# A change to a kernel

A Trainium2 kernel in raw Bass for eight cores. Each change is traced through the code before it is run; then its result is given, and at the end why.

## The inputs

From the reference program:

~~~python
D_MODEL = 1024
BATCH = 16
SEQ = 2048
DEPTH = 1
D_RNN = D_MODEL
H_R = 16
DH_R = D_RNN // H_R
RG_C = 8.0
CONV_W = 4
D_M = D_MODEL
H_M = 4
DH_M = D_M // H_M
CHUNK = 128
IN_SIZES = [D_RNN, D_RNN, D_M, D_M, D_M, H_M, H_M, D_MODEL, D_MODEL]
D_IN = sum(IN_SIZES)
EPS = 1e-6
def setup_inputs(seed: int = 0) -> dict:
    key = jax.random.key(seed)
    ks = jax.random.split(key, 24)
    L = DEPTH
    nrm = lambda k, shape, scale: jax.random.normal(k, shape, jnp.float32) * scale
    u = jax.random.uniform(ks[9], (L, D_RNN), jnp.float32, minval=0.9, maxval=0.999)
    s = u ** (1.0 / RG_C)
    rg_lambda = jnp.log(s) - jnp.log1p(-s)
    ml_b_f = jnp.broadcast_to(jnp.linspace(3.0, 6.0, H_M, dtype=jnp.float32), (L, H_M)) + nrm(ks[16], (L, H_M), 0.01)
    return {
        "x": nrm(ks[0], (BATCH, SEQ, D_MODEL), 1.0),
        "g_pre": 1.0 + nrm(ks[1], (L, D_MODEL), 0.05),
        "w_in": nrm(ks[2], (L, D_MODEL, D_IN), D_MODEL ** -0.5),
        "rg_conv_w": nrm(ks[3], (L, CONV_W, D_RNN), CONV_W ** -0.5),
        "rg_conv_b": nrm(ks[4], (L, D_RNN), 0.02),
        "rg_w_a": nrm(ks[5], (L, H_R, DH_R, DH_R), DH_R ** -0.5),
        "rg_b_a": nrm(ks[6], (L, D_RNN), 0.02),
        "rg_w_x": nrm(ks[7], (L, H_R, DH_R, DH_R), DH_R ** -0.5),
        "rg_b_x": nrm(ks[8], (L, D_RNN), 0.02),
        "rg_lambda": rg_lambda,
        "ml_conv_w": nrm(ks[10], (L, CONV_W, D_M), CONV_W ** -0.5),
        "ml_conv_b": nrm(ks[11], (L, D_M), 0.02),
        "ml_w_q": nrm(ks[12], (L, H_M, DH_M, DH_M), DH_M ** -0.5),
        "ml_w_k": nrm(ks[13], (L, H_M, DH_M, DH_M), DH_M ** -0.5),
        "ml_w_v": nrm(ks[14], (L, H_M, DH_M, DH_M), DH_M ** -0.5),
        "ml_b_i": nrm(ks[15], (L, H_M), 0.1),
        "ml_b_f": ml_b_f,
        "ml_norm_g": 1.0 + nrm(ks[17], (L, D_M), 0.05),
        "ml_skip": 1.0 + nrm(ks[18], (L, D_M), 0.05),
        "w_branch_r": nrm(ks[19], (L, D_RNN, D_MODEL), D_RNN ** -0.5),
        "w_branch_m": nrm(ks[20], (L, D_M, D_MODEL), D_M ** -0.5),
        "w_out": nrm(ks[21], (L, D_MODEL, D_MODEL), D_MODEL ** -0.5),
        "g_post": 1.0 + nrm(ks[22], (L, D_MODEL), 0.05),
    }
~~~

## The kernel

This version passes the check below. Parts that the changes do not touch are left out, as marked.

~~~python
import numpy as np
from contextlib import ExitStack
import concourse.bass as bass
import concourse.mybir as mybir
from concourse.bass_utils import run_bass_kernel_spmd
F32 = mybir.dt.float32
BF16 = mybir.dt.bfloat16
ALU = mybir.AluOpType
AF = mybir.ActivationFunctionType
D = 1024
KC = 8
T = 512
NSUB = 4
H = 4
EPS = 1e-6
NRING = 14
NYR = 12
NYM = 10
MATS = ("rx", "rz", "mx", "mz", "mo", "gr", "gm", "br", "bm", "wo")
PV_GPRE, PV_RCB, PV_RBA, PV_RBX, PV_LAM, PV_MCB, PV_MNG, PV_MSK = range(8)
PV_RCW = 8
PV_MCW = 12
NPV = 16
class Queue:
    def __init__(self, eng, ride):
        self.eng = eng
        self.ride = ride
        self.passed = {}
        self.held = None
    def wait_ge(self, sem, value):
        if value <= 0 or self.passed.get(sem.name, 0) >= value:
            return
        self.passed[sem.name] = value
        if self.held is not None:
            self.eng.wait_ge(*self.held)
        self.held = (sem, value)
        if not self.ride:
            self.stand()
    def stand(self):
        if self.held is not None:
            self.eng.wait_ge(*self.held)
            self.held = None
    def on(self, inst):
        if self.held is not None:
            inst._wait_ge(*self.held)
            self.held = None
        return inst
    def act(self, out, in_, func, **kw):
        if "accum_out" in kw:
            self.stand()
        return self.on(self.eng.activation(out, in_, func, **kw))
    def tt(self, out, a, b, op):
        return self.on(self.eng.tensor_tensor(out, a, b, op))
    def ts(self, out, a, s1, s2, op0, op1=None):
        if s2 is None:
            return self.on(self.eng.tensor_scalar(out, a, s1, None, op0))
        return self.on(self.eng.tensor_scalar(out, a, s1, s2, op0, op1))
    def stt(self, out, a, s, b, op0, op1):
        return self.on(self.eng.scalar_tensor_tensor(out, a, s, b, op0, op1))
    def scan(self, out, d0, d1, init, op0, op1):
        return self.on(self.eng.tensor_tensor_scan(out, d0, d1, init, op0, op1))
    def cp(self, out, in_):
        return self.on(self.eng.tensor_copy(out, in_))
    def memset(self, ap, val):
        return self.on(self.eng.memset(ap, val))
    def dma(self, out, in_, **kw):
        self.stand()
        return self.eng.dma_start(out=out, in_=in_, **kw)
def units_of(step, t, i, s):
    if step in ("MX", "MZ", "RX", "RZ"):
        return (step.lower(), 2 * i + s, 1)
    if step == "MO" and s == 0:
        return ("mo", 2 * i, 2)
    if step in ("GR", "GM", "BR", "BM"):
        return (step.lower(), i, 1)
    if step == "WO" and i % 2 == 0:
        return ("wo", 4 * s, 4)
    return None
def gap_steps(t, h, NT):
    gaps = [[] for _ in range(10)]
    if t > 0 and h < 2:
        merge = [(k, t - 1, d, 0) for d in range(4 * h, 4 * h + 4) for k in ("GR", "GM", "BR", "BM")]
        if h == 0:
            gaps[0].append(("GC", t, 0, 0))
            gaps[1].append(("GD", t, 0, 0))
            gaps[2].append(("GE", t, 0, 0))
        for gap, n in zip(gaps, (0, 0, 2, 2, 2, 2, 2, 2, 2, 2) if h == 0 else (2, 1, 1, 2, 2, 2, 2, 2, 2, 0)):
            for _ in range(n):
                gap.append(merge.pop(0))
    if h >= 2:
        a, b = 2 * (h - 2), 2 * (h - 2) + 1
        if t < NT - 1:
            n = t + 1
            gaps[0] += [("X1", n, 0, a)]
            gaps[1] += [("X2", n, 0, a)]
            gaps[3] += [("X3", n, 0, a)]
            gaps[4] += [("X1", n, 0, b)]
            gaps[5] += [("X2", n, 0, b)]
            gaps[7] += [("X3", n, 0, b)]
            if h == 3:
                gaps[8] += [("GA", n, 0, 0)]
                gaps[9] += [("GB", n, 0, 0), ("GB", n, 1, 0), ("GB", n, 2, 0)]
        if t > 0:
            p = t - 1
            gaps[5] += [("WO", p, a, 0)]
            gaps[6] += [("WO", p, a, 1), ("WM", p, a, 0)]
            gaps[7] += [("WO", p, b, 0), ("WY", p, a, 0)]
            gaps[8] += [("WO", p, b, 1), ("WM", p, b, 0)]
            gaps[9] += [("WY", p, b, 0)]
    return gaps
def period(t, h, prev, gaps):
    if prev:
        yield ("RS", *prev, 0)
        yield ("E0", *prev, 0)
    yield ("MX", t, h, 0)
    if prev:
        yield ("E1", *prev, 0)
    yield ("MX", t, h, 1)
    if prev:
        yield ("EH", *prev, 0)
    yield ("RX", t, h, 0)
    yield ("RX", t, h, 1)
    if prev:
        yield ("RB", *prev, 0)
        yield ("RB", *prev, 1)
    yield ("CV", t, h, 0)
    yield ("CV", t, h, 1)
    if t == 0:
        yield ("QW", t, h, 0)
    if prev:
        yield ("ET", *prev, 0)
    yield ("MZ", t, h, 0)
    yield ("RC", t, h, 0)
    yield ("MZ", t, h, 1)
    yield ("RC", t, h, 1)
    yield ("SC", t, h, 0)
    yield from gaps[0]
    yield ("QK", t, h, 0)
    yield from gaps[1]
    yield ("QK", t, h, 1)
    yield ("DM", t, h, 0)
    if prev:
        yield ("RZ", *prev, 0)
        yield ("RY", *prev, 0)
        yield ("RZ", *prev, 1)
        yield ("RY", *prev, 1)
    yield ("RG", t, h, 0)
    yield from gaps[2]
    yield ("RG", t, h, 1)
    yield ("DR", t, h, 0)
    yield ("RA", t, h, 0)
    yield ("KB", t, h, 0)
    yield ("VV", t, h, 0)
    yield from gaps[3]
    yield ("MO", t, h, 0)
    yield ("KB", t, h, 1)
    yield ("VV", t, h, 1)
    yield from gaps[4]
    yield ("MO", t, h, 1)
    yield ("LC", t, h, 0)
    yield ("L0", t, h, 0)
    yield from gaps[5]
    for s in range(1, NSUB):
        yield ("LC", t, h, s)
        yield ("L0", t, h, s)
        yield ("L2", t, h, s - 1)
        yield from gaps[5 + s]
    yield ("L2", t, h, 3)
    yield from gaps[9]
def steps(NT):
    for s in range(NSUB):
        yield ("X1", 0, 0, s)
# ... lines 173 to 213 left out
def build(NSEQ, S):
    NTILE = S // T
    NT = NSEQ * NTILE
    STEPS = list(steps(NT))
    nc = bass.Bass("TRN2", target_bir_lowering=False)
    es = ExitStack()
    def dram(name, shape, dt, kind):
        return nc.dram_tensor(name, list(shape), dt, kind=kind).ap()
    x_d = dram("x", [NSEQ * S, D], F32, "ExternalInput")
    wbig_d = dram("wbig", [40, 2, 128, KC, 128], F32, "ExternalInput")
    wqkv_d = dram("wqkv", [3, 128, 8, 256], F32, "ExternalInput")
    wgate_d = dram("wgate", [2, 128, 8, 128], F32, "ExternalInput")
    wif_d = dram("wif", [128, 8, 8], F32, "ExternalInput")
    pvec_d = dram("pvec", [128, NPV, 8], F32, "ExternalInput")
    bif_d = dram("bif", [4, 2], F32, "ExternalInput")
    gpost_d = dram("gpost", [1, D], F32, "ExternalInput")
    cid_d = dram("c_ident", [128, 128], F32, "ExternalInput")
    cmask_d = dram("c_mask", [128, 128], F32, "ExternalInput")
    out_d = dram("out", [NSEQ * S, D], F32, "ExternalOutput")
    wbf_d = dram("wbf", [40, 2, 128, KC, 128], BF16, "Internal")
    def sb(name, shape, dt=F32):
        return es.enter_context(nc.sbuf_tensor("s_" + name, list(shape), dt))
    ring = sb("ring", [128, NRING, KC, 128], BF16)
    xt = sb("xt", [128, 3, D])
    xs = sb("xs", [128, D], BF16)
    junk = sb("junk", [128, D], BF16)
    xnT = sb("xnT", [128, 2, KC, T], BF16)
    gpost_bc = sb("gpost_bc", [128, D])
    ident = sb("ident", [128, 128], BF16)
    ident32 = sb("ident32", [128, 128])
    maskT = sb("maskT", [128, 128])
    ones4 = sb("ones4", [4, 128])
    one1 = sb("one1", [4, 1])
    neghalf = sb("neghalf", [128, 4])
    eye4bc = sb("eye4bc", [4, 4, 4])
    pv = sb("pv", [128, NPV, 8])
    cv1 = sb("cv1", [128, 8])
    cvh = sb("cvh", [128, 8])
    hba = sb("hba", [128, 8])
    hbx = sb("hbx", [128, 8])
    ptmp = sb("ptmp", [128, 8])
    bif = sb("bif", [4, 2])
# ... lines 256 to 267 left out
    ss = sb("ss", [128, 4])
# ... lines 269 to 292 left out
    qT = sb("qT", [128, 2, T], BF16)
    kb = sb("kb", [128, NSUB, 256], BF16)
    wva = sb("wva", [128, NSUB, 260], BF16)
    to_ = sb("to_", [128, NSUB, 256])
    hn = sb("hn", [128, NSUB, 256], BF16)
    smT = sb("smT", [128, 2, 128], BF16)
    Cst = sb("Cst", [128, H + 1, 2, 260])
    Cbf = sb("Cbf", [128, 2, 2, 260], BF16)
    stats = sb("stats", [128, NSUB, 6])
    mv = sb("mv", [128, NSUB, 2])
    den = sb("den", [128, NSUB])
    epsv = sb("epsv", [128, NSUB])
    rs4 = sb("rs4", [128, NSUB])
    nmr = sb("nmr", [128, NSUB])
    trm = sb("trm", [128, 2, T])
    y1 = sb("y1", [128, T])
    y2 = sb("y2", [128, T])
    yT = sb("yT", [128, KC, T], BF16)
    obuf = sb("obuf", [128, D])
    ss2 = sb("ss2", [128, 2, 2])
    ms2 = sb("ms2", [128, 2])
    rs2 = sb("rs2", [128, 2])
    wqT = yT[:, 0:4, :].rearrange("p a (b c) -> p (a b) c", b=2)
    wkT = yT[:, 4:8, :].rearrange("p a (b c) -> p (a b) c", b=2)
    g_lf, g_B, g_A = trm[0:4, 0, :], y1[0:4, :], y2[0:4, :]
    ps = es.enter_context(nc.psum_tensor("ps", [128, 8, 512], F32))
    def bank(b):
        return ps[:, b, :]
    def bank_bf(b):
        return ps[:, b, :].bitcast(BF16)
    def sem(name):
        return es.enter_context(nc.semaphore(name))
    ld_const, ld_wif, ld_wa, ld_wx, ld_wq, ld_wk, ld_wv = [
        sem(n) for n in ("ld_const", "ld_wif", "ld_wa", "ld_wx", "ld_wq", "ld_wk", "ld_wv")]
    ld_ring = [sem("ld_ring%d" % i) for i in range(NRING)]
    st_ring = [sem("st_ring%d" % i) for i in range(NRING)]
    ld_cast = [sem("ld_cast%d" % i) for i in range(NRING)]
    ld_gpost = sem("ld_gpost")
    ld_x = [sem("ld_x0"), sem("ld_x1"), sem("ld_x2"), sem("ld_x3")]
    ld_res = [sem("ld_res0"), sem("ld_res1")]
    st_out = [sem("st_out0"), sem("st_out1")]
    pe_xT, pe_if, pe_gt, pe_rx, pe_ru, pe_rg, pe_rz = [
        sem(n) for n in ("pe_xT", "pe_if", "pe_gt", "pe_rx", "pe_ru", "pe_rg", "pe_rz")]
    pe_mx, pe_mc, pe_mz, pe_q, pe_qw, pe_kb, pe_vv, pe_mo = [
        sem(n) for n in ("pe_mx", "pe_mc", "pe_mz", "pe_q", "pe_qw", "pe_kb", "pe_vv", "pe_mo")]
    pe_dc, pe_p, pe_hT, pe_gr, pe_br, pe_gm, pe_bm, pe_wo = [
        sem(n) for n in ("pe_dc", "pe_p", "pe_hT", "pe_gr", "pe_br", "pe_gm", "pe_bm", "pe_wo")]
    a_pt, a_ss, a_xs, a_lf, a_ex, a_u, a_ti, a_a, a_sq, a_tz = [
        sem(n) for n in ("a_pt", "a_ss", "a_xs", "a_lf", "a_ex", "a_u", "a_ti", "a_a", "a_sq", "a_tz")]
# ... lines 342 to 349 left out
    v_y1, v_y2, v_yT, v_m2, v_ob = [sem(n) for n in ("v_y1", "v_y2", "v_yT", "v_m2", "v_ob")]
# ... lines 351 to 353 left out
    ROUND = (0, 1, 2, 3, 6)
    BANK_L = (4, 7)
    BANK_DC = 5
    groups = []
    for st, t, i, s in STEPS:
# ... lines 359 to 394 left out
        elif st == "GR":
            groups.append((("gr", t, i), [(a_tf, 16 * t + 2 * i + 1)]))
        elif st == "GM":
            groups.append((("gm", t, i), [(a_tf, 16 * t + 2 * i + 2)]))
        elif st == "BR":
            groups.append((("br", t, i), [(v_y1, 8 * t + i + 1)]))
        elif st == "BM":
            groups.append((("bm", t, i), [(v_y2, 8 * t + i + 1)]))
        elif st == "WO":
            groups.append((("wo", t, i, s), [(v_ob, 8 * t + 2 * i + s + 1)]))
    BANK = {key: ROUND[k % 5] for k, (key, _) in enumerate(groups)}
    EMPTIED = {key: (groups[k - 5][1] if k >= 5 else []) for k, (key, _) in enumerate(groups)}
    def used_up(st, t, i, s):
        g = 4 * t + i
        n = 2 * g + s
        return {"MX": (pe_mx, n + 1), "MZ": (pe_mz, n + 1), "RX": (pe_rx, n + 1), "RZ": (pe_rz, n + 1),
                "MO": (pe_mo, 2 * g + 2), "GR": (pe_gr, 8 * t + i + 1), "GM": (pe_gm, 8 * t + i + 1),
                "BR": (pe_br, 8 * t + i + 1), "BM": (pe_bm, 8 * t + i + 1),
                "WO": (pe_wo, 8 * t + 2 * (i + 1) + s + 1)}[st]
    LAST_STEP = {(st, t, i, s): x for x, (st, t, i, s) in enumerate(STEPS)}
    SLOT, LOADED, LOADS_AT, STORES_AT, STORED = {}, {}, {}, {}, {}
    pos, at = 0, -1
    held = [None] * NRING
    nfill = [0] * NRING
    ncast = [0] * NRING
    nstore = [0] * NRING
    for x, (st, t, i, s) in enumerate(STEPS):
        u = units_of(st, t, i, s)
        if u is None:
            continue
        kind, c, w = u
        first = (kind, c) not in STORED
        if pos % NRING + w > NRING:
            pos += NRING - pos % NRING
        slot = pos % NRING
        pos += w
        waits = []
        for k in range(slot, slot + w):
            if held[k] is not None:
                svs, last_use = held[k]
                at = max(at, last_use)
                waits += [sv for sv in svs if sv not in waits]
        if not first:
            waits += [STORED[kind, cc] for cc in range(c, c + w)]
        last = {"MO": ("MO", t, i, 1), "WO": ("WO", t, i + 1, s)}.get(st, (st, t, i, s))
        for k in range(slot, slot + w):
            done = [used_up(st, t, i, s)]
            if first:
                nstore[k] += 1
                STORED[kind, c + k - slot] = (st_ring[k], 16 * nstore[k])
                done.append((st_ring[k], 16 * nstore[k]))
            held[k] = (done, LAST_STEP[last])
        SLOT[st, t, i, s] = slot
        count = ncast if first else nfill
        count[slot] += w
        LOADED[st, t, i, s] = ((ld_cast if first else ld_ring)[slot], 16 * count[slot])
        if first:
            STORES_AT[x] = (st, t, i, s)
        where = at + 4 if first and at >= 0 else at
        assert where < x
        LOADS_AT.setdefault((where, first), []).append((st, t, i, s, waits))
    def slot_of(st, t, i, s):
        if st == "MO":
            s = 0
        elif st == "WO":
            i -= i % 2
        return SLOT[st, t, i, s]
    def loaded(st, t, i, s):
        if st == "MO":
            s = 0
        elif st == "WO":
            i -= i % 2
        return LOADED[st, t, i, s]
    def dsc(t, h, s):
        return dlt[:, t % 2, s * 4 + h:s * 4 + h + 1]
    def x_rows(k):
        if k < 4:
            return (xt[:, k, :] if k < 3 else obuf[:]), ld_x[k], 16
        return xt[:, 0, :], ld_x[0], 16 * (k - 2)
    def yr_slot(t, c):
        return (KC * t + c) % NYR
    def ym_slot(t, c):
        return (KC * t + c) % NYM
    def tensor_program(eng):
        q = Queue(eng, True)
        def mm(out, lhsT, rhs, start, stop):
            return q.on(eng.matmul(out, lhsT, rhs, start=start, stop=stop))
        def empty_bank(*key):
            for sem_, value in EMPTIED[key]:
                q.wait_ge(sem_, value)
            return bank(BANK[key])
        def proj(out, st, t, i, s, rhs):
            q.wait_ge(*loaded(st, t, i, s))
            w = ring[:, slot_of(st, t, i, s)]
            for k in range(KC):
                inst = mm(out, w[:, k, :], rhs(k), k == 0, k == KC - 1)
            return inst
        for st, t, i, s in STEPS:
            g = 4 * t + i
            n = 2 * g + s
            ns = 4 * g + s
            tsl = slice(s * 128, (s + 1) * 128)
            def xn(k, t=t):
                return xnT[:, t % 2, k, :]
            if st == "X3":
                q.wait_ge(v_set, 1)
                q.wait_ge(a_xs, 4 * t + s + 1)
                empty_bank("xT", t, s)
                b = bank_bf(BANK["xT", t, s])
                for k in range(KC):
                    inst = q.on(eng.transpose(b[:, k * 128:(k + 1) * 128], xs[:, k * 128:(k + 1) * 128], ident[:]))
                inst.then_inc(pe_xT, 1)
            elif st == "GA":
                q.wait_ge(ld_wif, 32)
                q.wait_ge(v_xnT, 4 * t + 4)
                b = empty_bank("gi", t)
                for k in range(KC):
                    inst = mm(b[0:36, :], wif[:, k, :], xn(k), k == 0, k == KC - 1)
                inst.then_inc(pe_if, 1)
            elif st == "GD":
                q.wait_ge(p_set, 2)
                q.wait_ge(v_set, 1)
# ... lines 517 to 637 left out
            elif st == "GM":
                proj(empty_bank("gm", t, i), st, t, i, s, xn).then_inc(pe_gm, 1)
            elif st == "BR":
                q.wait_ge(v_yr, 8 * t + 8)
                proj(empty_bank("br", t, i), st, t, i, s, lambda k, t=t: yrT[:, yr_slot(t, k), :]).then_inc(pe_br, 1)
            elif st == "BM":
                q.wait_ge(v_ym, 8 * t + 8)
                proj(empty_bank("bm", t, i), st, t, i, s, lambda k, t=t: ymT[:, ym_slot(t, k), :]).then_inc(pe_bm, 1)
            elif st == "WO":
                q.wait_ge(v_yT, 8 * t + 8)
                b = empty_bank("wo", t, i, s)
                q.wait_ge(*loaded(st, t, i, s))
# ... lines 650 to 653 left out
    def scalar_program(eng):
        q = Queue(eng, True)
        q.wait_ge(ld_const, 64)
        q.act(ptmp[:], pv[:, PV_LAM, :], AF.Exp, scale=-1.0).then_inc(a_pt, 1)
        q.wait_ge(a_pt, 1)
        q.act(ptmp[:], ptmp[:], AF.Ln, bias=1.0).then_inc(a_pt, 1)
        for st, t, i, s in STEPS:
            g = 4 * t + i
            n = 2 * g + s
            ns = 4 * g + s
            c = 2 * i + s
            if st == "X1":
                k = 4 * t + s
                xin, ld, value = x_rows(k)
                q.wait_ge(ld, value)
                q.wait_ge(v_ms, k - 3)
                q.wait_ge(a_ss, k)
                q.act(junk[:], xin, AF.Square, accum_out=ss[:, s:s + 1]).then_inc(a_ss, 1)
            elif st == "X2":
                k = 4 * t + s
                q.wait_ge(pe_xT, k)
                q.wait_ge(p_rstd, k + 1)
                q.act(xs[:], x_rows(k)[0], AF.Copy, scale=rstd[:, s:s + 1]).then_inc(a_xs, 1)
            elif st == "GA":
                q.wait_ge(pe_if, t + 1)
                q.wait_ge(v_set, 7)
                q.wait_ge(v_yT, 8 * t - 8)
                q.act(g_lf, bank(BANK["gi", t])[32:36, :], AF.Exp, bias=nbf[:, 0:1], scale=-1.0).then_inc(a_lf, 1)
                q.wait_ge(a_lf, 2 * t + 1)
                q.act(g_lf, g_lf, AF.Ln, bias=1.0).then_inc(a_lf, 1)
            elif st == "GC":
                q.wait_ge(v_g, 8 * (t + 1))
                q.wait_ge(v_rh, t)
                q.act(dl[:], dl0[:], AF.Exp).then_inc(a_ex, 1)
                q.act(g_A, g_A, AF.Exp).then_inc(a_ex, 1)
                q.act(g_B, g_B, AF.Exp, scale=-1.0).then_inc(a_ex, 1)
            elif st == "CV":
                q.wait_ge(pe_mc, n + 1)
                q.wait_ge(p_scm, n - 1)
                q.act(c32[:, s, :], bank(BANK["mc", n]), AF.Silu, bias=pv[:, PV_MCB, c:c + 1]).then_inc(a_c, 1)
                q.wait_ge(a_c, n + 1)
                q.act(cbf[:, s, :], c32[:, s, :], AF.Copy).then_inc(a_cb, 1)
            elif st == "MZ":
                q.wait_ge(pe_mz, n + 1)
                q.wait_ge(v_ym, n - 1)
                q.act(szm[:, s, :], bank(BANK["mz", n]), AF.Silu).then_inc(a_mz, 1)
            elif st == "QK":
                q.wait_ge(pe_q, n + 1)
                q.act(qT[:, s, :], bank(BANK["q", n]), AF.Copy).then_inc(a_q, 1)
            elif st == "VV":
                q.wait_ge(pe_vv, n + 1)
# ... lines 705 to 715 left out
            elif st == "LC":
# ... lines 717 to 725 left out
                q.wait_ge(v_wt, 2 * t + 2)
                q.act(Cbf[:, par, :, 0:257], Cst[:, hc, :, 0:257], AF.Copy, scale=dsc(t, i, s)).then_inc(a_C, 1)
            elif st == "EH":
                q.wait_ge(v_nm, g + 1)
# ... lines 730 to 733 left out
            elif st == "RC":
                q.wait_ge(pe_ru, n + 1)
                q.wait_ge(pe_rg, 2 * (n - 1))
                q.act(ubf[:, s, :], bank(BANK["ru", n]), AF.Identity, bias=pv[:, PV_RCB, c:c + 1]).then_inc(a_u, 1)
                q.wait_ge(v_b, n - 1)
                q.act(u32[:, s, :], bank(BANK["ru", n]), AF.Identity, bias=pv[:, PV_RCB, c:c + 1]).then_inc(a_u, 1)
            elif st == "RG":
                q.wait_ge(pe_rg, 2 * n + 1)
                q.act(tr[:, s, :], bank(BANK["ra", n]), AF.Tanh, bias=hba[:, c:c + 1], scale=0.5).then_inc(a_ti, 1)
                q.wait_ge(pe_rg, 2 * n + 2)
                q.wait_ge(v_u, n - 1)
                q.act(ti[:, s, :], bank(BANK["ri", n]), AF.Tanh, bias=hbx[:, c:c + 1], scale=0.5).then_inc(a_ti, 1)
            elif st == "RA":
                for p in range(2):
# ... lines 748 to 750 left out
                    q.wait_ge(v_hs, 2 * m - 3)
                    q.act(a_t[:, p, :], tr[:, p, :], AF.Exp, bias=cvh[:, cp:cp + 1], scale=cvh[:, cp:cp + 1]).then_inc(a_a, 1)
                    q.act(a2s[:, p, :], tr[:, p, :], AF.Exp, bias=cv1[:, cp:cp + 1], scale=cv1[:, cp:cp + 1]).then_inc(a_a, 1)
            elif st == "RS":
                for p in range(2):
                    q.wait_ge(a_a, 2 * (2 * g + p) + 2)
                    q.act(a2s[:, p, :], a2s[:, p, :], AF.Sqrt, bias=1.0, scale=-1.0).then_inc(a_sq, 1)
            elif st == "RZ":
                q.wait_ge(pe_rz, n + 1)
                q.wait_ge(v_yr, n - 1)
                q.act(tz[:, s, :], bank(BANK["rz", n]), AF.Tanh, scale=0.5).then_inc(a_tz, 1)
            elif st == "GR":
                q.wait_ge(pe_gr, 8 * t + i + 1)
                q.wait_ge(pe_gt, 2 * (t + 1) + 2 if t + 1 < NT else 0)
                q.wait_ge(v_y1, 8 * t + i)
                q.act(trm[:, 0, :], bank(BANK["gr", t, i]), AF.Tanh, scale=0.5).then_inc(a_tf, 1)
            elif st == "GM":
                q.wait_ge(pe_gm, 8 * t + i + 1)
                q.wait_ge(v_y2, 8 * t + i)
                q.act(trm[:, 1, :], bank(BANK["gm", t, i]), AF.Tanh, scale=0.5).then_inc(a_tf, 1)
            elif st == "WO":
                m = 8 * t + 2 * i + s
                q.wait_ge(pe_wo, m + 1)
                q.wait_ge(v_m2, 2 * (4 * t + i - 1))
                q.wait_ge(a_ss2, m)
                q.act(junk[:, 0:512], bank(BANK["wo", t, i, s]), AF.Square,
                      accum_out=ss2[:, i % 2, s:s + 1]).then_inc(a_ss2, 1)
    def vector_program(eng):
        q = Queue(eng, True)
        q.wait_ge(ld_const, 64)
        q.cp(ident[:], ident32[:]).then_inc(v_set, 1)
        for c in range(4):
            inst = q.cp(eye4bc[:, c, :], ident32[0:4, 0:4])
        inst.then_inc(v_set, 1)
        q.wait_ge(a_pt, 2)
        q.ts(cv1[:], ptmp[:], -8.0, None, ALU.mult).then_inc(v_set, 1)
        q.ts(cvh[:], ptmp[:], -4.0, None, ALU.mult).then_inc(v_set, 1)
        q.ts(hba[:], pv[:, PV_RBA, :], 0.5, None, ALU.mult).then_inc(v_set, 1)
        q.ts(hbx[:], pv[:, PV_RBX, :], 0.5, None, ALU.mult).then_inc(v_set, 1)
        q.ts(nbf[:], bif[:, 1:2], -1.0, None, ALU.mult).then_inc(v_set, 1)
        for st, t, i, s in STEPS:
            g = 4 * t + i
            n = 2 * g + s
            ns = 4 * g + s
            c = 2 * i + s
            seq, tl = divmod(t, NTILE)
            if st == "X1":
                q.wait_ge(a_ss, 4 * t + s + 1)
                q.wait_ge(p_rstd, 4 * t + s - 3)
                q.ts(ms[:, s:s + 1], ss[:, s:s + 1], 1.0 / D, EPS, ALU.mult, ALU.add).then_inc(v_ms, 1)
            elif st == "X3":
                q.wait_ge(pe_xT, 4 * t + s + 1)
                q.wait_ge(pe_gm, 8 * (t - 1))
                q.tt(xnT[:, t % 2, :, s * 128:(s + 1) * 128], bank_bf(BANK["xT", t, s]).rearrange("p (k t) -> p k t", k=KC),
                     pv[:, PV_GPRE, :].unsqueeze(2).to_broadcast([128, KC, 128]), ALU.mult).then_inc(v_xnT, 1)
            elif st == "GB" and i == 0:
                if tl == 0:
                    q.wait_ge(v_g, 8 * t)
                    q.memset(Bc[:], 0.0).then_inc(v_gst, 1)
                    q.memset(Gext[:, 0:1], 0.0).then_inc(v_gx, 1)
                else:
                    q.wait_ge(v_g, 8 * t)
                    q.cp(Gext[:, 0:1], Gext[:, 4:5]).then_inc(v_gx, 1)
                q.wait_ge(a_lf, 2 * t + 2)
                q.wait_ge(p_set, 2)
                q.wait_ge(v_gst, seq + 1)
                q.wait_ge(v_yT, 8 * t - 8)
                q.scan(g_B, one1[:, 0:1].to_broadcast([4, T]), g_lf, Bc[:, 0:1], ALU.mult, ALU.subtract).then_inc(v_g, 1)
                q.wait_ge(v_g, 8 * t + 1)
                q.cp(Bc[:], g_B[:, T - 1:T]).then_inc(v_g, 1)
                q.wait_ge(pe_if, t + 1)
                q.stt(g_A, bank(BANK["gi", t])[0:4, :], bif[:, 0:1], g_B, ALU.add, ALU.subtract).then_inc(v_g, 1)
            elif st == "GB" and i == 1:
                q.wait_ge(v_g, 8 * t + 3)
                q.wait_ge(v_gx, t + 1)
                q.scan(g_lf, g_A, g_A, Gext[:, 0:1], ALU.max, ALU.max).then_inc(v_g, 1)
                q.wait_ge(v_g, 8 * t + 4)
                q.cp(Gext[:, 1:5].unsqueeze(2), g_lf.rearrange("p (c t) -> p c t", t=128)[:, :, 127:128]).then_inc(v_g, 1)
            elif st == "GB":
                q.wait_ge(v_g, 8 * t + 5)
                q.wait_ge(a_ex, 3 * t)
                q.tt(dl0[:], Gext[:, 0:4], Gext[:, 1:5], ALU.subtract).then_inc(v_g, 1)
                Rb = Gext[:, 1:5].unsqueeze(2).to_broadcast([4, 4, 128])
                q.tt(g_A.rearrange("p (c t) -> p c t", t=128), g_A.rearrange("p (c t) -> p c t", t=128), Rb,
                     ALU.subtract).then_inc(v_g, 1)
                q.tt(g_B.rearrange("p (c t) -> p c t", t=128), g_B.rearrange("p (c t) -> p c t", t=128), Rb,
                     ALU.add).then_inc(v_g, 1)
            elif st == "GD":
                q.wait_ge(a_ex, 3 * t + 1)
                q.wait_ge(v_set, 2)
                q.wait_ge(pe_gt, 2 * t)
                q.tt(rhsd[:], dl[:].unsqueeze(2).to_broadcast([4, 4, 4]), eye4bc[:], ALU.mult).then_inc(v_rh, 1)
            elif st == "GE":
                b = bank(BANK["gt", t])
# ... lines 845 to 863 left out
            elif st == "KB":
                q.wait_ge(pe_kb, n + 1)
                q.cp(kb[:, 2 * s:2 * s + 2, :].rearrange("p a b -> p (a b)"), bank_bf(BANK["kb", n])[:, 0:512]).then_inc(v_kb, 1)
                if s == 0:
                    q.wait_ge(v_wt, 2 * t + 2)
# ... lines 869 to 871 left out
            elif st == "L0":
# ... lines 873 to 875 left out
                q.wait_ge(pe_p, ns - 1)
                q.tt(smT[:, s % 2, :], b[:, 0:128], maskT[:], ALU.mult).then_inc(v_sm, 1)
                q.wait_ge(v_C, 2 * ns)
                q.wait_ge(a_C, ns)
# ... lines 880 to 882 left out
                q.stt(Cst[:, hn_, :, 256], Cst[:, hc, :, 256], dsc(t, i, s),
                      b[:, 400:404].rearrange("p (k t) -> p k t", t=2)[:, :, 0], ALU.mult, ALU.add).then_inc(v_C, 1)
                q.stt(Cst[:, hn_, :, 0:256], Cst[:, hc, :, 0:256], dsc(t, i, s),
                      bank(BANK_DC).rearrange("p (k e) -> p k e", k=2), ALU.mult, ALU.add).then_inc(v_C, 1)
            elif st == "L2":
                Pv = bank(BANK_L[s % 2])[:, 128:385]
                q.wait_ge(pe_p, ns + 1)
                q.wait_ge(a_to, 2 * g + s // 2 + 1)
                q.stt(to_[:, s, :], to_[:, s, :], 1.0, Pv[:, 0:256], ALU.add, ALU.mult).then_inc(v_hm, 1)
                q.ts(den[:, s:s + 1], Pv[:, 256:257], -1.0, wtok[:, t % 2, s, 4 + i:5 + i], ALU.mult, ALU.max).then_inc(v_den, 1)
                q.wait_ge(v_den, 2 * ns + 1)
                q.tt(den[:, s:s + 1], den[:, s:s + 1], Pv[:, 256:257], ALU.max).then_inc(v_den, 1)
                q.wait_ge(v_hm, ns + 1)
                q.on(eng.bn_stats(stats[:, s, :], to_[:, s, :])).then_inc(v_bn, 1)
                q.wait_ge(v_bn, ns + 1)
                q.on(eng.bn_aggr(mv[:, s, :], stats[:, s, :])).then_inc(v_mv, 1)
            elif st == "E0":
                q.wait_ge(v_den, 8 * g + 8)
                q.wait_ge(p_rs, g)
                q.tt(epsv[:], den[:], den[:], ALU.mult).then_inc(v_ep, 1)
                q.wait_ge(v_ep, 2 * g + 1)
                q.wait_ge(v_mv, 4 * g + 4)
                q.stt(epsv[:], epsv[:], 4.0 * EPS, mv[:, :, 1], ALU.mult, ALU.add).then_inc(v_ep, 1)
            elif st == "E1":
                q.wait_ge(p_rs, g + 1)
                q.wait_ge(a_hn, 4 * g)
                q.stt(nmr[:], mv[:, :, 0], -1.0, rs4[:], ALU.mult, ALU.mult).then_inc(v_nm, 1)
            elif st == "ET":
                b = bank_bf(BANK["hT", g])
                for e in range(2):
# ... lines 913 to 916 left out
                    q.stt(scm[:, e, :], b[:, e * 512:(e + 1) * 512], pv[:, PV_MNG, ce:ce + 1], scm[:, e, :],
                          ALU.mult, ALU.add).then_inc(v_t1, 1)
                    q.wait_ge(v_t1, m + 1)
                    q.wait_ge(a_mz, m + 1)
                    q.wait_ge(pe_bm, 8 * ((8 * t + ce - NYM) // 8) + 8)
                    q.tt(ymT[:, ym_slot(t, ce), :], scm[:, e, :], szm[:, e, :], ALU.mult).then_inc(v_ym, 1)
            elif st == "RA":
                for p in range(2):
                    m = 2 * g + p
                    q.wait_ge(a_ti, 2 * m + 2)
                    q.wait_ge(a_u, 2 * m + 2)
                    q.stt(u32[:, p, :], ti[:, p, :], 1.0, u32[:, p, :], ALU.add, ALU.mult).then_inc(v_u, 1)
            elif st == "RB":
                q.wait_ge(a_sq, n + 1)
                q.wait_ge(v_u, n + 1)
                q.tt(a2s[:, s, :], a2s[:, s, :], u32[:, s, :], ALU.mult).then_inc(v_b, 1)
                q.wait_ge(v_b, n + 1)
                q.wait_ge(a_a, 2 * n + 2)
# ... lines 935 to 938 left out
                q.wait_ge(v_yr, n - 1)
                q.scan(hh[:, s, :], a_t[:, s, :], a2s[:, s, :], hst[:, c:c + 1], ALU.mult, ALU.add).then_inc(v_hs, 1)
                q.wait_ge(v_hs, 2 * n + 1)
                q.cp(hst[:, c:c + 1], hh[:, s, T - 1:T]).then_inc(v_hs, 1)
            elif st == "RY":
                q.wait_ge(a_tz, n + 1)
                q.wait_ge(v_hs, 2 * n + 2)
                q.stt(hh[:, s, :], bank(BANK["rz", n]), 0.25, hh[:, s, :], ALU.mult, ALU.mult).then_inc(v_hh, 1)
                q.wait_ge(v_hh, n + 1)
                q.wait_ge(pe_br, 8 * ((8 * t + c - NYR) // 8) + 8)
                q.stt(yrT[:, yr_slot(t, c), :], tz[:, s, :], 1.0, hh[:, s, :], ALU.add, ALU.mult).then_inc(v_yr, 1)
            elif st == "BR":
                m = 8 * t + i
                q.wait_ge(pe_br, m + 1)
                q.wait_ge(a_tf, 16 * t + 2 * i + 1)
                q.wait_ge(v_yT, m)
                q.stt(y1[:], trm[:, 0, :], 1.0, bank(BANK["br", t, i]), ALU.add, ALU.mult).then_inc(v_y1, 1)
            elif st == "BM":
                m = 8 * t + i
                q.wait_ge(pe_bm, m + 1)
                q.wait_ge(a_tf, 16 * t + 2 * i + 2)
                q.stt(y2[:], trm[:, 1, :], 1.0, bank(BANK["bm", t, i]), ALU.add, ALU.mult).then_inc(v_y2, 1)
                q.wait_ge(v_y1, m + 1)
                q.wait_ge(v_y2, m + 1)
                q.wait_ge(pe_wo, 8 * t)
                q.tt(yT[:, i, :], y1[:], y2[:], ALU.add).then_inc(v_yT, 1)
            elif st == "WM":
                k = 4 * t + i
                osl = i % 2
                q.wait_ge(a_ss2, 2 * k + 2)
                q.wait_ge(p_rs2, k - 1)
                q.tt(ms2[:, osl:osl + 1], ss2[:, osl, 0:1], ss2[:, osl, 1:2], ALU.add).then_inc(v_m2, 1)
                q.wait_ge(v_m2, 2 * k + 1)
                q.ts(ms2[:, osl:osl + 1], ms2[:, osl:osl + 1], 1.0 / D, 4.0 * EPS, ALU.mult, ALU.add).then_inc(v_m2, 1)
            elif st == "WY":
                k = 4 * t + i
                osl = i % 2
                q.wait_ge(ld_gpost, 16)
                q.wait_ge(p_rs2, k + 1)
                q.wait_ge(p_out, k)
                for hf in range(2):
                    q.stt(obuf[:, hf * 512:(hf + 1) * 512], bank(BANK["wo", t, i, hf]), rs2[:, osl:osl + 1],
                          gpost_bc[:, hf * 512:(hf + 1) * 512], ALU.mult, ALU.mult).then_inc(v_ob, 1)
    def gpsimd_program(eng):
        q = Queue(eng, True)
        def first_weights(st, t, i, s, waits):
            kind, c, w = units_of(st, t, i, s)
            for sem_, value in waits:
                q.wait_ge(sem_, value)
            slot = SLOT[st, t, i, s]
            for k in range(w):
                pair, half = divmod(c + k, 2)
                q.dma(ring[:, slot + k], wbig_d[4 * MATS.index(kind) + pair, half],
                      max_dma_last_dim=4096).then_inc(ld_cast[slot], 16)
# ... lines 993 to 1010 left out
        for x, (st, t, i, s) in enumerate(STEPS):
# ... lines 1012 to 1015 left out
            if st == "X1":
                k = 4 * t + s
                q.wait_ge(v_ms, k + 1)
                q.wait_ge(a_xs, k - 3)
                q.tt(rstd[:, s:s + 1], ms[:, s:s + 1], neghalf[:, 0:1], ALU.pow).then_inc(p_rstd, 1)
            elif st in ("DM", "DR"):
                buf, hist, dg, row0 = (mxb, hisM, dgM, PV_MCW) if st == "DM" else (rxb, hisR, dgR, PV_RCW)
# ... lines 1023 to 1049 left out
            elif st == "SC":
                for e in range(2):
# ... lines 1052 to 1054 left out
                    q.wait_ge(v_ym, m - 1)
                    q.ts(scm[:, e, :], c32[:, e, :], pv[:, PV_MSK, ce:ce + 1], 0.0, ALU.mult, ALU.add).then_inc(p_scm, 1)
            elif st == "E0":
                q.wait_ge(v_ep, 2 * g + 2)
                q.wait_ge(v_nm, g)
                q.wait_ge(a_hn, 4 * g)
                q.tt(rs4[:], epsv[:], neghalf[:], ALU.pow).then_inc(p_rs, 1)
            elif st == "RY" and i == 3 and s == 1 and tl == NTILE - 1 and t < NT - 1:
                q.wait_ge(v_hs, 2 * (2 * g + s) + 2)
                q.memset(hst[:], 0.0).then_inc(p_h0, 1)
            elif st == "WM":
# ... lines 1066 to 1068 left out
                q.wait_ge(v_ob, 2 * k - 2)
                q.tt(rs2[:, osl:osl + 1], ms2[:, osl:osl + 1], neghalf[:, 0:1], ALU.pow).then_inc(p_rs2, 1)
            elif st == "WY":
                k = 4 * t + i
                q.wait_ge(v_ob, 2 * k + 2)
                q.wait_ge(ld_res[k % 2], 16 * (k // 2 + 1))
                q.tt(xt[:, 1 + k % 2, :], obuf[:], xt[:, 1 + k % 2, :], ALU.add).then_inc(p_out, 1)
    def sync_program(eng):
        q = Queue(eng, False)
        def rows(t, s):
            seq, tl = divmod(t, NTILE)
            r0 = seq * S + tl * T + s * 128
            return slice(r0, r0 + 128)
        def weights(st, t, i, s, waits):
            kind, c, w = units_of(st, t, i, s)
            for sem_, value in waits:
                q.wait_ge(sem_, value)
            slot = SLOT[st, t, i, s]
            for k in range(w):
                pair, half = divmod(c + k, 2)
                q.dma(ring[:, slot + k], wbf_d[4 * MATS.index(kind) + pair, half]).then_inc(ld_ring[slot], 16)
        def keep_weights(st, t, i, s):
            kind, c, w = units_of(st, t, i, s)
            slot = SLOT[st, t, i, s]
            q.wait_ge(*LOADED[st, t, i, s])
            for k in range(w):
                pair, half = divmod(c + k, 2)
                q.dma(wbf_d[4 * MATS.index(kind) + pair, half], ring[:, slot + k]).then_inc(st_ring[slot + k], 16)
        def input_rows(k):
            if k < 4 * NT:
                if k >= 4:
                    q.wait_ge(a_xs, k)
                xin, ld, value = x_rows(k)
                q.dma(xin, x_d[rows(k // 4, k % 4), :]).then_inc(ld, 16)
        def residual_rows(k):
            if k < 4 * NT:
                q.wait_ge(a_xs, 4)
                q.wait_ge(st_out[k % 2], 16 * (k // 2))
                q.dma(xt[:, 1 + k % 2, :], x_d[rows(k // 4, k % 4), :]).then_inc(ld_res[k % 2], 16)
        def store_rows(k):
            q.wait_ge(p_out, k + 1)
            q.dma(out_d[rows(k // 4, k % 4), :], xt[:, 1 + k % 2, :]).then_inc(st_out[k % 2], 16)
# ... lines 1111 to 1137 left out
        for k in range(NRING):
            q.wait_ge(st_ring[k], 16 * nstore[k])
        q.wait_ge(st_out[0], 16 * 2 * NT)
        q.wait_ge(st_out[1], 16 * 2 * NT)
    block = es.enter_context(nc.Block())
    @block.tensor
    def _(e):
        tensor_program(e)
    @block.scalar
    def _(e):
        scalar_program(e)
    @block.vector
    def _(e):
        vector_program(e)
    @block.gpsimd
    def _(e):
        gpsimd_program(e)
    @block.sync
    def _(e):
        sync_program(e)
    es.close()
    return nc
def prep_weights(inp):
# ... lines 1161 to 1175 left out
    for n in ("ml_w_q", "ml_w_k", "ml_w_v"):
        W = np.asarray(inp[n][0], f)
        if n != "ml_w_v":
            W = W.transpose(0, 2, 1)
# ... lines 1180 to 1182 left out
    for n in ("rg_w_a", "rg_w_x"):
        W = np.asarray(inp[n][0], f)
        G = np.zeros((128, 8, 128), f)
# ... lines 1186 to 1202 left out
_NC_CACHE = {}
def kernel(**inputs):
    x = np.asarray(inputs["x"], np.float32)
    B, S, _ = x.shape
# ... lines 1207 to 1222 left out
~~~

## The check

Each version is built for the chip and then run in the instruction-level simulator with its race detector on. The run must end, and the outputs must be finite and agree with the reference within bounds. A version can fail by a data race, a semaphore race, a deadlock, NaN or inf, wrong values, a read of memory that it has not written, or a refusal by the build. The simulator fills memory that was never written with NaN and refuses most reads of bytes that still belong to an earlier tile.

## Change 1, to the kernel above

~~~diff
--- before.py
+++ after.py
@@ -15,7 +15,7 @@
 EPS = 1e-6
 NRING = 14
 NYR = 12
-NYM = 10
+NYM = 12
 MATS = ("rx", "rz", "mx", "mz", "mo", "gr", "gm", "br", "bm", "wo")
 PV_GPRE, PV_RCB, PV_RBA, PV_RBX, PV_LAM, PV_MCB, PV_MNG, PV_MSK = range(8)
 PV_RCW = 8
@@ -78,35 +78,36 @@
     return None
 def gap_steps(t, h, NT):
     gaps = [[] for _ in range(10)]
-    if t > 0 and h < 2:
-        merge = [(k, t - 1, d, 0) for d in range(4 * h, 4 * h + 4) for k in ("GR", "GM", "BR", "BM")]
-        if h == 0:
-            gaps[0].append(("GC", t, 0, 0))
-            gaps[1].append(("GD", t, 0, 0))
-            gaps[2].append(("GE", t, 0, 0))
-        for gap, n in zip(gaps, (0, 0, 2, 2, 2, 2, 2, 2, 2, 2) if h == 0 else (2, 1, 1, 2, 2, 2, 2, 2, 2, 0)):
+    if h < 3 and t > 0:
+        merge = [(k, t - 1, d, 0) for d in range(KC) for k in ("GR", "GM", "BR", "BM")]
+        share = merge[11 * h:11 * h + 11]
+        for gap, n in zip(gaps, ((2, 0, 1, 1, 1, 2, 1, 1, 1, 1), (1, 1, 1, 1, 1, 2, 1, 1, 1, 1),
+                                 (1, 1, 1, 1, 1, 1, 1, 1, 1, 1))[h]):
             for _ in range(n):
-                gap.append(merge.pop(0))
-    if h >= 2:
-        a, b = 2 * (h - 2), 2 * (h - 2) + 1
-        if t < NT - 1:
-            n = t + 1
-            gaps[0] += [("X1", n, 0, a)]
-            gaps[1] += [("X2", n, 0, a)]
-            gaps[3] += [("X3", n, 0, a)]
-            gaps[4] += [("X1", n, 0, b)]
-            gaps[5] += [("X2", n, 0, b)]
-            gaps[7] += [("X3", n, 0, b)]
-            if h == 3:
-                gaps[8] += [("GA", n, 0, 0)]
-                gaps[9] += [("GB", n, 0, 0), ("GB", n, 1, 0), ("GB", n, 2, 0)]
-        if t > 0:
-            p = t - 1
-            gaps[5] += [("WO", p, a, 0)]
-            gaps[6] += [("WO", p, a, 1), ("WM", p, a, 0)]
-            gaps[7] += [("WO", p, b, 0), ("WY", p, a, 0)]
-            gaps[8] += [("WO", p, b, 1), ("WM", p, b, 0)]
-            gaps[9] += [("WY", p, b, 0)]
+                gap.append(share.pop(0))
+    if h in (1, 2) and t < NT - 1:
+        n = t + 1
+        a, b = 2 * (h - 1), 2 * (h - 1) + 1
+        gaps[0] += [("X1", n, 0, a)]
+        gaps[1] += [("X2", n, 0, a)]
+        gaps[3] += [("X3", n, 0, a)]
+        gaps[4] += [("X1", n, 0, b)]
+        gaps[5] += [("X2", n, 0, b)]
+        gaps[7] += [("X3", n, 0, b)]
+    if h == 3 and t < NT - 1:
+        n = t + 1
+        gaps[0] += [("GA", n, 0, 0)]
+        gaps[2] += [("GB", n, 0, 0)]
+        gaps[3] += [("GB", n, 1, 0)]
+        gaps[4] += [("GB", n, 2, 0)]
+        gaps[6] += [("GC", n, 0, 0)]
+        gaps[8] += [("GD", n, 0, 0)]
+        gaps[9] += [("GE", n, 0, 0)]
+    if h == 3 and t > 0:
+        p = t - 1
+        for s in range(NSUB):
+            gaps[5 + s] += [("WO", p, s, 0), ("WO", p, s, 1), ("WM", p, s, 0)]
+            gaps[6 + s] += [("WY", p, s, 0)]
     return gaps
 def period(t, h, prev, gaps):
     if prev:
@@ -236,8 +237,8 @@
     ring = sb("ring", [128, NRING, KC, 128], BF16)
     xt = sb("xt", [128, 3, D])
     xs = sb("xs", [128, D], BF16)
-    junk = sb("junk", [128, D], BF16)
-    xnT = sb("xnT", [128, 2, KC, T], BF16)
+    junk = sb("junk", [128, T], BF16)
+    xnT = sb("xnT", [128, 3, KC, T], BF16)
     gpost_bc = sb("gpost_bc", [128, D])
     ident = sb("ident", [128, 128], BF16)
     ident32 = sb("ident32", [128, 128])
@@ -306,7 +307,6 @@
     nmr = sb("nmr", [128, NSUB])
     trm = sb("trm", [128, 2, T])
     y1 = sb("y1", [128, T])
-    y2 = sb("y2", [128, T])
     yT = sb("yT", [128, KC, T], BF16)
     obuf = sb("obuf", [128, D])
     ss2 = sb("ss2", [128, 2, 2])
@@ -314,7 +314,7 @@
     rs2 = sb("rs2", [128, 2])
     wqT = yT[:, 0:4, :].rearrange("p a (b c) -> p (a b) c", b=2)
     wkT = yT[:, 4:8, :].rearrange("p a (b c) -> p (a b) c", b=2)
-    g_lf, g_B, g_A = trm[0:4, 0, :], y1[0:4, :], y2[0:4, :]
+    g_lf, g_B, g_A = trm[0:4, 0, :], y1[0:4, :], trm[0:4, 1, :]
     ps = es.enter_context(nc.psum_tensor("ps", [128, 8, 512], F32))
     def bank(b):
         return ps[:, b, :]
@@ -495,7 +495,7 @@
             ns = 4 * g + s
             tsl = slice(s * 128, (s + 1) * 128)
             def xn(k, t=t):
-                return xnT[:, t % 2, k, :]
+                return xnT[:, t % 3, k, :]
             if st == "X3":
                 q.wait_ge(v_set, 1)
                 q.wait_ge(a_xs, 4 * t + s + 1)
@@ -668,10 +668,12 @@
                 q.wait_ge(ld, value)
                 q.wait_ge(v_ms, k - 3)
                 q.wait_ge(a_ss, k)
-                q.act(junk[:], xin, AF.Square, accum_out=ss[:, s:s + 1]).then_inc(a_ss, 1)
+                q.wait_ge(pe_xT, k)
+                q.act(xs[:], xin, AF.Square, accum_out=ss[:, s:s + 1]).then_inc(a_ss, 1)
             elif st == "X2":
                 k = 4 * t + s
                 q.wait_ge(pe_xT, k)
+                q.wait_ge(a_ss, k + 1)
                 q.wait_ge(p_rstd, k + 1)
                 q.act(xs[:], x_rows(k)[0], AF.Copy, scale=rstd[:, s:s + 1]).then_inc(a_xs, 1)
             elif st == "GA":
@@ -766,14 +768,14 @@
                 q.act(trm[:, 0, :], bank(BANK["gr", t, i]), AF.Tanh, scale=0.5).then_inc(a_tf, 1)
             elif st == "GM":
                 q.wait_ge(pe_gm, 8 * t + i + 1)
-                q.wait_ge(v_y2, 8 * t + i)
+                q.wait_ge(v_yT, 8 * t + i)
                 q.act(trm[:, 1, :], bank(BANK["gm", t, i]), AF.Tanh, scale=0.5).then_inc(a_tf, 1)
             elif st == "WO":
                 m = 8 * t + 2 * i + s
                 q.wait_ge(pe_wo, m + 1)
                 q.wait_ge(v_m2, 2 * (4 * t + i - 1))
                 q.wait_ge(a_ss2, m)
-                q.act(junk[:, 0:512], bank(BANK["wo", t, i, s]), AF.Square,
+                q.act(junk[:], bank(BANK["wo", t, i, s]), AF.Square,
                       accum_out=ss2[:, i % 2, s:s + 1]).then_inc(a_ss2, 1)
     def vector_program(eng):
         q = Queue(eng, True)
@@ -800,8 +802,8 @@
                 q.ts(ms[:, s:s + 1], ss[:, s:s + 1], 1.0 / D, EPS, ALU.mult, ALU.add).then_inc(v_ms, 1)
             elif st == "X3":
                 q.wait_ge(pe_xT, 4 * t + s + 1)
-                q.wait_ge(pe_gm, 8 * (t - 1))
-                q.tt(xnT[:, t % 2, :, s * 128:(s + 1) * 128], bank_bf(BANK["xT", t, s]).rearrange("p (k t) -> p k t", k=KC),
+                q.wait_ge(pe_gm, 8 * (t - 2))
+                q.tt(xnT[:, t % 3, :, s * 128:(s + 1) * 128], bank_bf(BANK["xT", t, s]).rearrange("p (k t) -> p k t", k=KC),
                      pv[:, PV_GPRE, :].unsqueeze(2).to_broadcast([128, KC, 128]), ALU.mult).then_inc(v_xnT, 1)
             elif st == "GB" and i == 0:
                 if tl == 0:
@@ -957,11 +959,11 @@
                 m = 8 * t + i
                 q.wait_ge(pe_bm, m + 1)
                 q.wait_ge(a_tf, 16 * t + 2 * i + 2)
-                q.stt(y2[:], trm[:, 1, :], 1.0, bank(BANK["bm", t, i]), ALU.add, ALU.mult).then_inc(v_y2, 1)
+                q.stt(trm[:, 1, :], trm[:, 1, :], 1.0, bank(BANK["bm", t, i]), ALU.add, ALU.mult).then_inc(v_y2, 1)
                 q.wait_ge(v_y1, m + 1)
                 q.wait_ge(v_y2, m + 1)
                 q.wait_ge(pe_wo, 8 * t)
-                q.tt(yT[:, i, :], y1[:], y2[:], ALU.add).then_inc(v_yT, 1)
+                q.tt(yT[:, i, :], y1[:], trm[:, 1, :], ALU.add).then_inc(v_yT, 1)
             elif st == "WM":
                 k = 4 * t + i
                 osl = i % 2
~~~

### Trace

1. Hunks in order.
 - `NYM` 10→12: `ymT` ring and its `pe_bm` wait.
 - `gap_steps`: merges of tile t-1 spread over h=0..2; X1/X2/X3 of t+1 at h=1,2; GA/GB/GC/GD/GE of t+1 at h=3; WO/WM/WY at h=3.
 - `junk` halves; `xnT` gets three slots; `y2` is removed.
 - `g_A` becomes `trm[0:4, 1, :]`.
 - `xn` and X3 use `t % 3`.
 - scalar X1 writes `xs` behind `pe_xT >= k`; X2 adds `a_ss >= k + 1`.
 - GM waits `v_yT` in place of `v_y2`; the WO square uses all of `junk`.
 - X3 waits `pe_gm 8*(t-2)`; BM works in place in `trm[:, 1, :]`.

2. Merge counts. h=0: 2+0+1+1+1+2+1+1+1+1 = 11; h=1: 11; h=2: 10. The slices hold 11, 11 and 10, so no pop from an empty list. At h=0, gap 0 takes GR0, GM0 and gap 1 none; gap 2 takes BR0. BR waits `v_yr, 8 * t + 8`, which needs RY of (t-1, h=3). That RY stands in period (t, 0) before `gaps[2]`. BM0 in gap 3 needs `v_ym`, and ET of prev is earlier still. Both order correctly.

3. `ymT`/`yrT` rings at 12 slots. ET (t, c=4) waits `pe_bm 8*((8t+4-12)//8)+8` = 8t, all merges of t-1. BM(t-1, 7) is the last item of h=2 gap 9; ET for c=4 runs in period h=3. c=0..3 need only tile t-2. At NYM=10, c=2 would have needed BM(t-1,7) in period h=2, ahead of its step, so 12 fits the new order. `yrT` was 12 already and RY c=4 is also in period 3.

4. `xnT` with three slots. X3 of tile n overwrites tile n-3. Its last PE reader is GM(n-3, 7), reached at `pe_gm` 8(n-2), exactly `8 * (t - 2)`. Matmuls complete in program order, so earlier readers are finished too. During tile t, h=1 the live slots are t-1 (merges), t, and t+1 (writes): distinct mod 3.

5. Does `g_A` in `trm` collide with the merges? GA(t+1) on the scalar engine waits `v_yT, 8 * t - 8`, i.e. 8t for tile t+1: all merges of t-1, which ended in h=2. GB i=0 waits the same before its scan and its later `g_A` write. In the other direction, GR(t-1, 0) waits `pe_gt` 2t+2, so GD(t), now at h=3 of tile t-1, is through. GM follows GR on the same in-order queue, behind that wait. PE lines of GD are left out, but the old `y2` relied on the same chain for the PE read.

6. BM in place: `trm[:, 1, :]` is read and written by vector, then read by the `yT` add. GM(i+1) overwrites it after `v_yT >= 8t+i+1`, which the add increments. That also covers the `v_y2` write. Each BM(i) precedes GM(i+1) in the merge order, so the scalar queue is not held by its own successor.

7. GC/GD/GE early. `dl` is guarded by `v_rh`, `rhsd` by `pe_gt, 2 * t`, `dl0` by `a_ex, 3 * t`. GE(t+1) writes `wtok`/`dlt`; the printed reads index `t % 2`, so the slot overwritten is tile t-1's. Its last printed readers, LC, L0 and L2 of (t-1, 3), lie a whole tile earlier. LC's read reaches vector through `a_C`. Lines of GE are left out.

8. Banks go round five. gi: GA(h=3) is group k; QK0, QK1, RZ0, RZ1 take k+1..k+4, if DM adds none (PE lines left out). RG0's first group is then k+5 and waits for gi, whose consumer GB i=0 stands in gap 2, after RG0. Is that a cycle? Vector has no RG branch; GB i=0 waits `a_lf`, `pe_if`, `v_yT`, all from earlier steps, so vector passes while PE holds. No cycle. gt at gap 8 is followed by two wo groups and two MX before k+5, with GE in gap 9 earlier.
 wo(2,1) is the fifth group after wo(0,0). `gaps[6]` puts WY(0) before WO(1, ·), so `v_ob` is reached in time.

9. Weight ring. WO order is (0,0), (0,1), (1,0), (1,1), (2,0), ..., as before; eight slots are held at once, of 14. WO(2,1) can take slots of WO(0,0), last used at WO(1,0), an earlier step. First-time WO(0,1) replaces units from around RX to RZ of that period, well over four steps back, so `assert where < x` holds. The h=0..2 merges are one wide, with some 14 units between reuse.

10. `junk`: only WO writes it now, chained by `a_ss2, m`; [128, 512] matches the bank. `ss2` keeps its `v_m2` wait.

11. `xs` as the square's destination. X1(k) waits `pe_xT >= k`, so the transposes of row k-1 have read `xs`; X2(k) waits `a_ss >= k+1`, ordering the two writes. In the gaps, X3 a (gap 3) precedes X1 b (gap 4), so the wait is met. The prologue is the open point. `for s in range(NSUB): yield ("X1", 0, 0, s)` is printed and then lines are left out. If X2 and X3 follow within the same body, X1(1) waits for X3(0), earlier in order. If all four X1 come first, X1(1) would wait for `pe_xT` 1, which needs X2(0) queued behind it: a hang. The printed lines do not settle it.

12. Space: per partition `xnT` +8192, `junk` -1024, `y2` -2048; `ymT`, if its hidden declaration follows `NYM`, +2048. That is about +7 KiB; many declarations are left out and the total cannot be formed.

13. Sync moves with the step list; `input_rows` waits `a_xs, k` and `residual_rows` waits `st_out`. The call sites are left out. The waits printed refer to earlier steps.

14. Weighing. Aliasing, slot counts and waits close on printed lines. The riskiest new access is `g_A` in `trm[:, 1, :]`, closed by `q.wait_ge(v_yT, 8 * t - 8)` and by GR's `pe_gt` wait. The remaining risk is the prologue order in front of X1's `pe_xT` wait, which would be a hang, and space. The forecast is a pass, with deadlock as the main alternative.

Verdict before the run: it passes the check (chance of passing: 60 in 100).

### Result

The version deadlocked.

~~~text
DeadlockException: Deadlock detected!
simulate(): machine quiescent with 25 timeline(s) still parked — deadlock:
  core 0 I-10364: parked on SemWait { wait: SyncWait { sync_type: semaphore, id: 180, ant_name: Some("pe_wo"), wait_mode: sem_ge_imm, wait_value: Some(5), wait_reg: None }, receive_overhead_ns: 4 }
  core 0 I-13016: parked on SemWait { wait: SyncWait { sync_type: semaphore, id: 200, ant_name: Some("a_ss2"), wait_mode: sem_ge_imm, wait_value: Some(6), wait_reg: None }, receive_overhead_ns: 7 }
  core 0 I-16240: parked on SemWait { wait: SyncWait { sync_type: semaphore, id: 232, ant_name: Some("v_m2"), wait_mode: sem_ge_imm, wait_value: Some(6), wait_reg: None }, receive_overhead_ns: 35 }
  core 0 I-17467: parked on SemWait { wait: SyncWait { sync_type: semaphore, id: 121, ant_name: Some("st_ring0"), wait_mode: sem_ge_imm, wait_value: Some(112), wait_reg: None }, receive_overhead_ns: 0 }
  core 0 I-2121: parked on SemWait { wait: SyncWait { sync_type: semaphore, id: 115, ant_name: Some("ld_ring8"), wait_mode: sem_ge_imm, wait_value: Some(160), wait_reg: None }, receive_overhead_ns: 29 }
[cut]
~~~

## Trying a fix

PE waits for `ld_ring8` at 160, the reload for WO(0,2,0) in slots 8-11. Scalar waits for its `pe_wo` 5; `a_ss2` 6 and `v_m2` 6 are WM 2 behind it. Sync waits for `st_ring0` at 112: the seventh store from slot 0, that of wo unit 0, first loaded for WO(0,0,0). The list is cut. Slots 8-11 were last used by RZ and MO(1,3,1), so `at` puts the reload at MO(1,3,1), three steps before WO(0,0,0), whose step carries the store in `STORES_AT`. The same sync queue waits before it issues that store. The change put all WO into h=3 (`for s in range(NSUB):`); before, WO(0,2,0) came a period later than WO(0,0,0). As long as the same sync queue issues both the store and the reload that waits for it, a repair must place a reload no earlier than the steps that store its units. The placement loop covers every kind without reordering WO.

~~~diff
--- before.py
+++ after.py
@@ -414,4 +414,5 @@
     LAST_STEP = {(st, t, i, s): x for x, (st, t, i, s) in enumerate(STEPS)}
     SLOT, LOADED, LOADS_AT, STORES_AT, STORED = {}, {}, {}, {}, {}
+    STORE_STEP = {}
     pos, at = 0, -1
     held = [None] * NRING
@@ -437,4 +438,5 @@
         if not first:
             waits += [STORED[kind, cc] for cc in range(c, c + w)]
+            at = max([at] + [STORE_STEP[kind, cc] for cc in range(c, c + w)])
         last = {"MO": ("MO", t, i, 1), "WO": ("WO", t, i + 1, s)}.get(st, (st, t, i, s))
         for k in range(slot, slot + w):
@@ -443,4 +445,5 @@
                 nstore[k] += 1
                 STORED[kind, c + k - slot] = (st_ring[k], 16 * nstore[k])
+                STORE_STEP[kind, c + k - slot] = x
                 done.append((st_ring[k], 16 * nstore[k]))
             held[k] = (done, LAST_STEP[last])
~~~

The reload for WO(0,2,0) moves to the step of WO(0,0,0), still before its own step, so `assert where < x` holds. Slot reuse already puts a reload at its predecessor's storing step, as MX(1,0,0) at RZ(0,1,0), so a step's store very likely precedes its loads. No first load follows, and counts and space are unchanged. The left-out store and residual call sites, or a race later in the run, remain the risk; a pass is the likelier outcome. Chance of passing: 78 in 100.

The patched version passed the check.

The run confirms the cure; the patched version was not run on a chip. The reload now waits at WO(0,0,0), so sync issues the store first. Given up is the reload's earlier place in the queue. The next reload, that of WO(0,2,1), does not move: its slots 0-3 were last used at WO(0,1,0), so it was already placed later. The forecast guessed at the left-out call sites, and the pass shows only that this order works. No second fault showed, and no other printed place needs mending.

## Why change 1 failed

The deciding rule is in the code: sync is one in-order queue with standing waits (`Queue(eng, False)`), so it must not wait for an increment that it issues later itself.

`at` follows only the last use of the slots overwritten, while the `STORED` wait concerns the slots that the unit was first loaded into. Nothing tied the two together. Before the change only distance protected them: the reload's slots had last been used by a WO step, after the store. A chip would hang too (not run): the queue waits on itself.

The trace in hindsight. Step 9 went wrong. It says "WO order is (0,0), (0,1), (1,0), (1,1), (2,0), ..., as before" and checked only slots and `assert where < x`. It never set the `STORED` wait against the step at which the reload is issued. Its "eight slots are held at once, of 14" is false as well: the reload for WO(0,2,0) goes into slots 8-11 while WO(0,0,0) and WO(0,0,1) still have slots 0-7, which makes twelve.

The order is as before, the distance is not. Formerly ten slots of MX to MO also lay between the first and second use of the unit, and the slots taken were last used by WO(0,1,1). Now only WO(0,0,1)'s four slots lie between, so 4 + 4 + 4 fit in 14. `units_of`, the `at` loop and `gap_steps` show this.

Step 13's "The waits printed refer to earlier steps" is false for `STORED`. Step 14's "Aliasing, slot counts and waits close on printed lines" is false for the same wait. The hang that step 14 feared, in the X1 prologue, is no fault: the patched version has the same prologue and wait, and passed.

To carry over. When a schedule change brings the first and second use of a cached weight closer together, compute the step at which the reload is issued and check that the store it waits for is issued earlier on the same queue.
